# A change to a kernel

A Trainium2 kernel in raw Bass. Each change is traced through the code before it is run; then its result is given, and at the end why.

## The inputs

From the reference program:

~~~python
D_MODEL = 1024
BATCH = 1
SEQ = 256
DEPTH = 1
N_META = 16
CHUNK = 128
META_PAD = (-N_META) % CHUNK
RET_HEADS = 8
RET_DK = 64
RET_DV = 128
RET_QK_W = RET_HEADS * RET_DK
RET_V_W = RET_HEADS * RET_DV
MLA_HEADS = 8
MLA_Q_RANK = 384
MLA_KV_RANK = 256
MLA_NOPE = 64
MLA_ROPE = 32
MLA_DV = 64
MLA_QK = MLA_NOPE + MLA_ROPE
D_FF = ((-(-8 * D_MODEL // 3) + 255) // 256) * 256
ROPE_BASE = 10000.0
RMS_EPS = 1e-6
GN_EPS = 1e-5
SPLIT_SIZES = (RET_QK_W, RET_QK_W, RET_V_W, RET_V_W, MLA_Q_RANK, MLA_KV_RANK, MLA_ROPE, D_MODEL, D_MODEL)
SPLIT_IDX = tuple(int(s) for s in np.cumsum(SPLIT_SIZES)[:-1])
D_IN = int(sum(SPLIT_SIZES))
DEPTH_2 = 2
N_EVEN = (DEPTH_2 + 1) // 2
N_ODD = DEPTH_2 // 2
MIX_W = D_MODEL
A_WIDTH = MIX_W // 2
A_GROUPS = 8
A_GDIM = A_WIDTH // A_GROUPS
B_WIDTH = MIX_W // 2
B_HEADS = 8
B_HDIM = B_WIDTH // B_HEADS
QBLOCK = 128
C_HEADS = 4
C_V = MIX_W // C_HEADS
C_QK = C_V // 2
C_CHUNK = 128
CONV_W = 4
D_FF_2 = 4 * D_MODEL
EPS = 1e-6
def setup_inputs(seed=0):
    out = dict(first_inputs(seed))
    for name, value in second_inputs(seed + 1).items():
        if name != "x":
            out[name + "_2"] = value
    return out
def setup_inputs(seed=0):
    import zlib
    import numpy as np
    out = dict(_drawn_inputs(seed))
    spreads = {}
    factors = {'norm_mix_w': 2.985,
     'ret_gn_w': 6.405,
     'mla_q_norm_w': 8.0,
     'mla_kv_norm_w': 8.0,
     'norm_ffn_w': 3.245,
     'sg_ln_g_2': 3.972,
     'sg_ln_b_2': 8.0,
     'sb_q_norm_g_2': 5.48,
     'sb_k_norm_g_2': 5.459,
     'od_conv_b_2': 8.0,
     'od_i_b_2': 64.0,
     'od_out_norm_g_2': 3.643}
    for name, (base, spread) in spreads.items():
        noise = np.random.default_rng([zlib.crc32(name.encode()), seed]).standard_normal(out[name].shape)
        drawn = base * np.exp(spread * noise) if base else spread * noise
        out[name] = jnp.asarray(drawn.astype(out[name].dtype))
    for name, factor in factors.items():
        out[name] = (out[name] * factor).astype(out[name].dtype)
    return out
~~~

## The kernel

This version passes the check below. Parts that the changes do not touch are left out, as marked.

~~~python
from contextlib import ExitStack
import concourse.bass as bass
from concourse import mybir
F32 = mybir.dt.float32
F32R = mybir.dt.float32r
ALU = mybir.AluOpType
ACT = mybir.ActivationFunctionType
AX_X = mybir.AxisListType.X
P = 128
D = 1024
KT = D // P
S = 256
META = 16
L = S + META
# ... lines 15 to 17 left out
RING = 4
# ... lines 19 to 22 left out
KEY_BLOCKS = [(0, 128), (128, 128), (256, 16)]
# ... lines 24 to 41 left out
PAR_COLS = {}
# ... lines 43 to 52 left out
        self.engine, self.sems, self.step = engine, sems, step
        self.base, self.here, self.i, self.per = {}, {}, None, {}
# ... lines 55 to 57 left out
    def post(self, ins, name):
        ins.then_inc(self.sems[name], 1)
        self.here[name] = self.here.get(name, 0) + 1
        self.engine.wait_ge(self.sems[name], self.value(name))
    def run(self, ins):
        self.post(ins, self.step)
    def enter(self, i, per):
        self.flush()
        self.i, self.per = i, per
# ... lines 67 to 70 left out
        self.here, self.i, self.per = {}, None, {}
# ... lines 72 to 84 left out
def plan_chunks(w):
    chunks, index = [], {}
    def add(name, *parts):
        index[name] = len(chunks)
# ... lines 89 to 124 left out
    half = w["w_ffn_down"][0]
# ... lines 126 to 145 left out
def build(nc, w, params, consts, late, ln_gb, out):
    chunks, index = plan_chunks(w)
# ... lines 148 to 154 left out
    with ExitStack() as ctx:
        def sb(name, shape, dt=F32):
            return ctx.enter_context(nc.sbuf_tensor(name, shape, dt))
        sems = Sems(lambda name: ctx.enter_context(nc.semaphore(name)))
# ... lines 159 to 167 left out
        r_all = sb("r_all", [P, 3, L])
        kr = sb("kr", [P, L])
        small = sb("small", [P, 72])
        reg = {k: sb(k, [P, n]) for k, n in REGION.items()}
        proj = ctx.enter_context(nc.psum_tensor("proj", [P, 4, 512], F32))
        aux = ctx.enter_context(nc.psum_tensor("aux", [P, 4, 512], F32))
        def C(name):
            a, n = CONST_COLS[name]
            return cst[:, a:a + n]
        def V(name, j=0):
            a, _ = PAR_COLS[name]
# ... lines 179 to 183 left out
        def f(name, a, *dims):
            n = 1
            for d in dims:
                n *= d
            ap = reg[name][:, a:a + n]
            if len(dims) == 1:
                return ap
            if len(dims) == 2:
                return ap.rearrange("p (a b) -> p a b", a=dims[0])
            return ap.rearrange("p (a b c) -> p a b c", a=dims[0], b=dims[1])
        def W(part, n, off, kt, cols):
            t = (whi, wlo)[part]
            return t[:, n % RING, off:off + kt * cols].rearrange("p (k n) -> p k n", k=kt)
        def turned(k):
            return proj[:, k - 2, 0:L] if k in (4, 5) else aux[:, k % 6, 0:L]
        query_chunks = (index["uq0"], index["uq1"])
# ... lines 200 to 202 left out
        def by_head(ap):
            heads = ap.rearrange("p (k h c) -> p k h c", k=3, h=4)
            return [heads[:, :, :, 0:64], heads[:, :, :, 64:96]]
        def bc(ap, n):
            return ap[:, None, :].to_broadcast([ap.shape[0], n, ap.shape[1]])
# ... lines 208 to 213 stand in the diff
        gat = small[:, 32:48]
        stat = small[:, 48:54]
        both_gains = small[:, 64:72]
        x_tok = f("f1", 0, 3, D)
        warm = f("f3", 0, P)
# ... lines 219 to 226 left out
        line, gamma = f("f6", 0, LINE)[0:8], f("f6", LINE, LINE)[0:8]
        rel_meta = f("f5", 0, S)
        sd = f("f6", 0, 2, 2, S)
        sd_meta = f("f6", 4 * S, 2, S)
        rows16 = f("f6", 2048, S)[0:16]
        d_sq = f("f2", 0, 8, S)
        free = cst[:, N_CONST:N_CONST + N_FREE]
        dec_pairs = [f("f6", 6 * S, 2, REACH), free.rearrange("p (a t) -> p a t", a=2), f("f1", 2304, 2, REACH)]
        def decays(h):
            ap = dec_pairs[h // 2 % 3][:, h % 2, :]
            return bass.AP(ap.tensor, ap.offset, [ap.ap[0], [P, 2], [1, S]])
# ... lines 238 to 244 stand in the diff
        prob = f("f1", 2048, 2, 2, L)
        pt = (f("f6", 1536, 3, S), cst[:, late_at:late_at + 3 * S].rearrange("p (a t) -> p a t", a=3))
        rows8 = r_all[0:8, 1, 0:S]
        yr = f("f3", 0, 8, S)
        def o_mla(a):
            return free[:, a * S:(a + 1) * S] if a < 3 else kr[:, 0:S]
        def scores_of(h):
            return proj[:, 2:4, :] if h % 2 else aux[:, 0:2, :]
# ... lines 253 to 258 left out
        M0 = dict(tag="m0", n=D_MLP // 256, kt=2, k0=D_FF // P)
        M1 = dict(tag="m1", n=D_MLP // 256, kt=2, k0=D_FF // P + D_MLP // 256)
        loop_first = {d["tag"]: index[d["tag"] + "A0"] for d in (FFN, M0, M1)}
        loop_last = [index[f"{d['tag']}B{d['n'] - 1}"] for d in (FFN, M0, M1)]
# ... lines 263 to 273 stand in the diff
        def ckv_split(a, k):
            flat = v[:, a, 3:8, :].rearrange("p k t -> p (k t)")
            return flat[:, k * L:(k + 1) * L]
        @block.sync
        def _(sp):
            def load(n, i=None):
                if n >= RING:
                    sp.wait_ge(sems["lo_ready"], at(lambda m: m - RING + 1, n, i))
                off = 0
                for part in chunks[n]:
                    src, kt, width = part[:3]
                    c = None if len(part) < 4 else (part[3] if i is None else i * 2 + part[3])
                    dst = raw[:, n % RING, off:off + kt * width].rearrange("p (k n) -> p k n", k=kt)
                    for rows in ((0, P),) if n != in_halves else ((0, P // 2), (P // 2, P)):
                        rows = slice(*rows)
                        sp.dma_start(dst[rows], src(c)[rows]).then_inc(sems[f"raw_landed{n % RING}"], 16)
# ... lines 290 to 292 left out
            for half, x_sem, w_sem in ((0, "x_left", "first_left"), (1, "x_right", "raw_landed0")):
                c = slice(512 * half, 512 * half + 512)
# ... lines 295 to 298 left out
                sp.dma_start(raw[:, 0, 1024 * half:1024 * half + 1024].rearrange("p (k n) -> p k n", k=4),
                             first[:, 4 * half:4 * half + 4]).then_inc(sems[w_sem], 16)
# ... lines 301 to 316 left out
            for d, tag in ((FFN, "ffn"), (M0, "m0"), (M1, "m1")):
# ... lines 318 to 325 left out
                if tag == "ffn":
                    sp.wait_ge(sems["merged"], 1)
                    sp.dma_start(f("f6", 0, 8, P), w["sg_w_2"][0].rearrange("g t s -> t g s")).then_inc(sems["sg_in"], 16)
                    sp.dma_start(f("f6", 1024, 2, 512), ln_gb).then_inc(sems["sg_in"], 16)
# ... lines 330 to 335 left out
        def _(pe):
            mm = nc.tensor.matmul
            def split_mm(o, w_of, x_of, kt, first=True, last=True, skip=False, gate=None):
                ins = None
                for k in range(kt):
                    if gate:
                        gate(k)
                    for j, (a, b) in enumerate(((0, 0), (0, 1), (1, 0))):
                        ins = mm(o, w_of(a, k), x_of(b, k), start=first and k == 0 and j == 0,
                                 stop=last and k == kt - 1 and j == 2, skip_group_check=skip)
                return ins
            def read_out(name):
                pe.wait_ge(sems["proj_free"], order[index.get(name, name)] + 1)
            def begin(n):
                if not isinstance(n, str):
                    pe.wait_ge(sems["lo_ready"], n + 1)
                m = order[n]
                if m >= 2:
                    pe.wait_ge(sems["proj_free"], m - 1)
                return m, 2 * (m % 2)
            def finish(ins):
                ins.then_inc(sems["chunk_used"], 1)
# ... lines 358 to 366 left out
            def project(name, blocks=2, src=u, t0=0, t=L, kt=KT, width=256, m=P, step=P, off=0, gate=None, between=None):
                n = index[name]
                _, b = begin(n)
# ... lines 370 to 376 left out
            def project_tokens(name, width=256, gate=None):
                n = index[name]
                _, b = begin(n)
# ... lines 380 to 412 left out
                    ins = nc.tensor.transpose(turned(k)[:, t:t + m], x_tok[0:m, b, k * P:(k + 1) * P], C("ident")[0:m, 0:m])
# ... lines 414 to 417 left out
            for k0 in (0, 4):
                if k0:
                    pe.wait_ge(sems["lo_ready"], 1)
# ... lines 421 to 449 left out
            for b in range(2):
                for hh in range(2):
                    if b == hh == 0:
                        read_out("rv3")
                    for q in range(4):
                        ins = mm(aux[:, 2 * b + hh, q * P:(q + 1) * P], rv_feat[:, 4 * hh + q, META + b * P:META + (b + 1) * P],
                                 C("centre"), start=True, stop=True)
                    ins.then_inc(sems["rv_turned"], 1)
            pe.wait_ge(sems["rv_tok_ready"], 1)
            for h in range(HEADS):
                p0 = 32 * (h % 4)
                ins = mm(aux[p0:p0 + META, 0, (h // 4) * P:(h // 4 + 1) * P], rv_feat[:, h, 0:META], C("centre"), start=True, stop=True)
            ins.then_inc(sems["rv_turned"], 1)
            n = index["c1"]
            _, b = begin(n)
            split_mm(proj[:, b, 0:S], lambda a, k: W(a, n, 0, KT, 256)[:, k, 0:P], lambda a, k: u[:, a, k, META:L], KT)
            finish(split_mm(proj[:, b + 1, 0:L], lambda a, k: W(a, n, 0, KT, 256)[:, k, P:2 * P], lambda a, k: u[:, a, k, :], KT))
            n2 = index["c2"]
            _, b = begin(n2)
            split_mm(proj[:, b, 0:L], lambda a, k: W(a, n2, 0, KT, 160)[:, k, 0:P], lambda a, k: u[:, a, k, :], KT)
            finish(split_mm(proj[0:96, b + 1, 0:L], lambda a, k: W(a, n2, 0, KT, 160)[:, k, 64:160], lambda a, k: u[:, a, k, :], KT))
# ... lines 471 to 477 left out
            def ret_values(h):
                pe.wait_ge(sems["sd_ready"], h + 1)
                if h >= 2:
                    pe.wait_ge(sems["d_sq_ready"], h - 1)
# ... lines 482 to 492 left out
            read_out("c2")
            mm(aux[0:96, 1, 0:L], C("rot_mla")[64:96, 0:96], akr[64:96, :], start=True, stop=True).then_inc(sems["kr_rotated"], 1)
            pe.wait_ge(sems["rv_tok_ready"], 5)
            ret_scores(0)
            for h in range(HEADS):
# ... lines 498 to 503 left out
                project(f"rg{h}" if h < 4 else f"gm{h - 4}", t0=META, t=S, between=heads)
                if h == 0:
                    _, b = begin("low_norm")
                    pe.wait_ge(sems["low_sq_ready"], 1)
                    for j in range(3):
                        mm(proj[:, b, 0:S], C("ones"), low_sq[:, j * S:(j + 1) * S], start=j == 0, stop=j == 2)
                    for j in range(2):
                        ins = mm(proj[:, b + 1, 0:L], C("ones"), low_sq[:, 3 * S + j * L:3 * S + (j + 1) * L], start=j == 0, stop=j == 1)
                    ins.then_inc(sems["low_sumsq"], 1)
            def query_chunk(j):
                n = index[f"uq{j}"]
                _, b = begin(n)
                for q in range(2):
                    ins = split_mm(proj[:, b, q * S:(q + 1) * S],
                                   lambda a, k: W(a, n, 0, 3, 384)[:, k, q * P:(q + 1) * P],
# ... lines 519 to 546 stand in the diff
                for b in range(2):
                    ins = mm(scores_of(h)[:, b, 0:L], q_all[0:96, h, b * P:(b + 1) * P], k_all[0:96, h, :], start=True, stop=True)
                ins.then_inc(sems["mla_scores"], 1)
            def mla_turn(h):
                pe.wait_ge(sems["mla_exp"], h + 1)
# ... lines 552 to 555 left out
                for j, (t, m) in enumerate(KEY_BLOCKS):
                    for b in range(2):
                        o = aux[:, 2, j * S + b * P:j * S + (b + 1) * P] if j < 2 else aux[0:m, 3, b * P:(b + 1) * P]
                        ins = nc.tensor.transpose(o, prob[:, h % 2, b, t:t + m], C("ident"))
                ins.then_inc(sems["prob_turned"], 1)
            def mla_values(a):
                pe.wait_ge(sems["pt_ready"], 2 * a + 2)
                pe.wait_ge(sems["inv_ready"], a + 1)
                for b in range(2):
                    for e in range(2):
                        inv = inverse[a % 2][:, 2 * e + b:2 * e + b + 1].to_broadcast([P, 64])
                        ins = mm(aux[64 * e:64 * e + 64, 2, b * P:(b + 1) * P], inv, C("ident"), start=True, stop=True)
                ins.then_inc(sems["inv_spread"], 1)
                for j, (t, m) in enumerate(KEY_BLOCKS):
                    for e in range(2):
                        h = 2 * a + e
                        ins = mm(aux[64 * e:64 * e + 64, 3, S:2 * S], v_tok[0:m, j, 64 * h:64 * h + 64], pt[e][0:m, j, :],
                                 start=j == 0, stop=j == 2)
                ins.then_inc(sems["mla_out"], 1)
            def half_chunk(name, j):
                n = index[name]
# ... lines 577 to 583 stand in the diff
                    finish(ins)
            def spread_pair(i):
                m, _ = begin(f"sp{i}")
                for e in range(2):
# ... lines 588 to 606 stand in the diff
                    pe.wait_ge(sems["y_ret_ready"], 2)
                mla_turn(2 * a)
                if a < 3:
                    mla_scores(2 * a + 2)
                half_chunk(first, 0)
# ... lines 612 to 623 left out
            for c in range(2):
                n = index[f"mo{c}"]
                _, b = begin(n)
                for k0, k1 in ((0, 3), (3, 4)):
                    for j in range(4):
                        for k in range(k0, k1):
                            if c == j == 0:
                                pe.wait_ge(sems["y_mla_ready"], k + 1)
                            for s, (x, y) in enumerate(((0, 0), (0, 1), (1, 0))):
                                ins = mm(proj[:, b + j // 2, (j % 2) * S:(j % 2 + 1) * S], W(x, n, 0, 4, 512)[:, k, j * P:(j + 1) * P],
                                         u[:, y, k, META:L], start=k == 0 and s == 0 and j % 2 == 0, stop=k == 3 and s == 2,
                                         skip_group_check=True)
                finish(ins)
            def project_late(names, cut, ready, per=2):
                for k0, k1 in ((0, cut), (cut, KT)):
                    for name in names:
                        n = index[name]
                        b = begin(n)[1] if k0 == 0 else 2 * (order[n] % 2)
                        for j in range(2):
                            for k in range(k0, k1, 2):
                                if name == names[0] and j == 0:
                                    pe.wait_ge(sems[ready], k // per + 1)
                                ins = split_mm(proj[:, b + j, 0:S],
                                               lambda a, q: W(a, n, 0, KT, 256)[:, k + q, j * P:(j + 1) * P],
                                               lambda a, q: v[:, a, k + q, :], 2, first=k == 0, last=k == 6, skip=True)
                        if k1 == KT:
                            finish(ins)
            project_late(["wo0"], 4, "merged_ready")
            for c in range(1, 4):
                project(f"wo{c}", src=v, t=S)
            def hidden_layer(d, norm_no):
                tag, n_h, kt, k0 = d["tag"], d["n"], d["kt"], d["k0"]
                g = loop_first[tag]
                def up(n, k, i=None, gate=None):
                    pe.wait_ge(sems["lo_ready"], at(lambda m: m + 1, n, i))
# ... lines 659 to 669 left out
                def down(n, k, i=None, first=False, last=False):
                    pe.wait_ge(sems["lo_ready"], at(lambda m: m + 1, n, i))
# ... lines 672 to 683 left out
                pe.wait_ge(sems["proj_free"], order[g - 1] if order[g - 1] % 2 else order[g - 1] + 1)
                up(g, 0, gate=by_pair(norm_no))
                pe.wait_ge(sems["proj_free"], order[g - 1] + 1)
# ... lines 687 to 703 left out
                ins = nc.tensor.transpose(aux[:, 2 + g // 4, (g % 4) * P:(g % 4 + 1) * P], f("f6", 0, 8, P)[:, g, :], C("ident"))
# ... lines 705 to 741 left out
            def sb_values(a):
                pe.wait_ge(sems["sb_attn"], a + 1)
                attn = f("f1", 768 * a, 2, 384)
                bank = 2 * (order["yb"] % 2) + a // 2
# ... lines 746 to 763 left out
            _, b = begin("mixed")
# ... lines 765 to 773 left out
            _, b = begin("ya_turn")
# ... lines 775 to 806 left out
                    ins = nc.tensor.transpose(aux[0:4, 1 + j, b * P:(b + 1) * P], gat[:, 8 * b + 4 * j:8 * b + 4 * j + 4], C("ident"))
# ... lines 808 to 812 left out
                ins = nc.tensor.transpose(aux[:, 0, 4 * b:4 * b + 4], rows[0:4, 0, b * P:(b + 1) * P], C("ident")[0:4, 0:4])
# ... lines 814 to 827 left out
            def o_scores(h):
                if h >= 2:
                    pe.wait_ge(sems["o_mean"], h - 1)
                bank = aux[:, h % 2, :]
                mm(bank[:, 0:S], oqk[:, 4 + h, 0:P], oqk[:, h, :], start=True, stop=True)
                mm(bank[:, S:S + P], oqk[:, 4 + h, P:S], oqk[:, h, P:S], start=True, stop=True).then_inc(sems["o_scores"], 1)
# ... lines 834 to 880 left out
            for k in range(KT):
                if k % 2 == 0:
                    pe.wait_ge(sems["final_ready"], k // 2 + 1)
                for b in range(2):
                    bank = proj[:, 2 * b + k // 4, :]
                    ins = nc.tensor.transpose(bank[:, (k % 4) * P:(k % 4 + 1) * P], x2[:, k, b * P:(b + 1) * P], C("ident"))
# ... lines 887 to 889 left out
        def _(eng):
# ... lines 891 to 893 left out
            def split(n, i=None):
                eng.wait_ge(sems[f"raw_landed{n % RING}"], at(lambda m: landed[m], n, i))
                if n >= RING:
                    eng.wait_ge(sems["chunk_used"], at(lambda m: m - RING + 1, n, i))
                wd = width_of(n)
                if n in query_chunks:
                    hi, src = by_kind(whi[:, n % RING, 0:wd]), by_head(raw[:, n % RING, 0:wd])
# ... lines 901 to 904 left out
            def pump(n):
                while done[0] <= min(n + AHEAD, len(chunks) - 1):
                    split(done[0])
                    done[0] += 1
            def root(src, dst, scale, eps_ap, name):
                A.post(act(dst, src, ACT.Sqrt, bias=eps_ap, scale=scale), name)
            def read_out(name):
                eng.wait_ge(sems["proj_free"], order[index.get(name, name)] + 1)
# ... lines 913 to 939 left out
            for name in ("rq0", "rq1", "rk0", "rk1", "rv0", "rv1", "rv2", "rv3", "c0", "c1", "c2"):
                pump(index[name])
                if name == "rk1":
                    A.post(act(small[:, 4:8], par[:, PAR_COLS["decay_meta"][0]:PAR_COLS["decay_meta"][0] + 4], ACT.Exp), "lg_ready")
                if name == "rv0":
                    eng.wait_ge(sems["gamma_arg"], 1)
                    A.post(act(gamma, gamma, ACT.Exp), "gamma_ready")
                    nc.scalar.dma_start(gamma_rows, gamma[:, None, :].to_broadcast([HEADS, COPIES, LINE])).then_inc(sems["gamma_out"], 16)
                    for g in range(2):
                        A.post(act(sd_meta[:, g, :], rel_meta, ACT.Exp, scale=lg_meta[:, g:g + 1]), "dec_meta")
# ... lines 950 to 953 left out
            read_out("c2")
            A.post(act(low_sq, low[:, 0:3 * S + 2 * L], ACT.Square), "low_sq_ready")
            def low_norm(b):
                eng.wait_ge(sems["low_sumsq"], 1)
                root(proj[:, b, 0:S], r_all[:, 1, 0:S], 1.0 / 384, eps, "root_ready")
                root(proj[:, b + 1, 0:L], r_all[:, 2, :], 1.0 / 256, eps, "root_ready")
                for j in range(3):
                    A.post(act(v[:, 0, j, :], acq[:, j, :], ACT.Copy, scale=V("q_norm", j)), "low_hi")
                for j in range(2):
                    A.post(act(ckv_split(0, j), ackv[:, j, :], ACT.Copy, scale=V("kv_norm", j)), "low_hi")
            def ret_squares(h):
                eng.wait_ge(sems["y_ret_part"], h + 1)
                A.post(act(d_sq[:, h, :], aux[:, 2 * (h % 2) + 1, 0:S], ACT.Square), "d_sq_ready")
            for h in range(HEADS):
                name = f"rg{h}" if h < 4 else f"gm{h - 4}"
                pump(index[name])
                b = 2 * (order[index.get(name, name)] % 2)
                if h == 1:
                    low_norm(2 * (order["low_norm"] % 2))
# ... lines 973 to 977 left out
                if h < 4:
                    eng.wait_ge(sems["gate_scaled"], h + 1)
                    A.post(act(proj[:, b:b + 2, 0:S], rg[:, 2 * h:2 * h + 2, :], ACT.Tanh, scale=0.5), "gate_tanh")
                else:
                    read_out(name)
                    t = th_m[:, 2 * (h - 4):2 * (h - 4) + 2, :]
                    A.post(act(t, t, ACT.Tanh, scale=0.5), "gate_tanh")
            ret_squares(HEADS - 1)
            def gate(j):
                read_out(f"gr{j}")
                t = yr[:, 2 * j:2 * j + 2, :]
                A.post(act(t, t, ACT.Tanh, scale=0.5), "gate_tanh")
            def mla_exp(h):
                eng.wait_ge(sems["neg_max"], h + 1)
# ... lines 992 to 998 stand in the diff
                A.post(ins, "mla_exp")
            def y_ret_hi(e):
                eng.wait_ge(sems["chunk_used"], index["uv"] + 1)
                read_out(f"sp{2 * e + 1}")
                heads = slice(4 * e, 4 * e + 4)
                A.post(act(v[:, 0, heads, :], rg[:, heads], ACT.Copy, scale=0.5), "y_ret_hi")
            def mla_factor(a):
                eng.wait_ge(sems["inv_spread"], a + 1)
                A.post(act(o_mla(a), aux[:, 2, 0:S], ACT.Copy), "inv_kept")
            def y_mla_hi(a):
# ... lines 1009 to 1025 stand in the diff
                pump(first)
                if a < 3:
                    mla_exp(2 * a + 2)
                    mla_exp(2 * a + 3)
                if a < 2:
# ... lines 1031 to 1044 left out
            for j in range(4):
                eng.wait_ge(sems["merged"], j + 1)
                A.post(act(v[:, 0, 2 * j:2 * j + 2, :], yr[:, 2 * j:2 * j + 2], ACT.Copy, scale=0.5), "merged_hi")
            def norm(source, gain, norm_no, second=False):
                for c in range(4):
                    if isinstance(source, str):
                        pump(index[f"{source}{min(c + 1, 3)}"])
                        read_out(f"{source}{c}")
# ... lines 1053 to 1055 left out
                    for k in (2 * c, 2 * c + 1):
                        A.post(act(u[:, 0, k, META:L], x2[:, k, :], ACT.Copy, scale=gain(k)), "u_hi")
                    ins = act(f("f2", 0, KT, S)[:, 2 * c:2 * c + 2, :], pair, ACT.Square)
                    if second:
                        A.run(ins)
                        for k in (2 * c, 2 * c + 1):
                            ins = act(f("f3", 0, KT, S)[:, k, :], x2[:, k, :], ACT.Square, scale=V("final", k))
# ... lines 1063 to 1068 left out
                root(aux[:, 0, 0:S], r_all[:, 0, 0:S], 1.0 / D, eps, "root_ready")
            def hidden_layer(d):
                tag, n_h, k0 = d["tag"], d["n"], d["k0"]
                g = loop_first[tag]
                def step(n, k, i=None):
# ... lines 1074 to 1080 left out
                    def buffer_free():
                        if k >= 1:
                            eng.wait_ge(sems["chunk_used"], at(lambda m: m, g + 2 * k - 1, i))
# ... lines 1084 to 1156 left out
            pb = 2 * (order["ya_turn"] % 2)
            A.post(act(v[:, 0, 0:4, :], proj[:, pb:pb + 2, :].rearrange("p a (b t) -> p (a b) t", b=2), ACT.Copy), "y_even_hi")
            for a in range(2):
                eng.wait_ge(sems["sb_out"], a + 1)
                bank = proj[:, 2 * (order["yb"] % 2) + a, :].rearrange("p (b t) -> p b t", b=2)
# ... lines 1162 to 1226 left out
        def _(eng):
# ... lines 1228 to 1233 left out
        def _(eng):
            ve = nc.vector
# ... lines 1236 to 1238 left out
            def tt(o, a, b, op):
                return ve.tensor_tensor(o, a, b, op)
            def stt(o, a, s, b, op0, op1):
                return ve.scalar_tensor_tensor(out=o, in0=a, scalar=s, in1=b, op0=op0, op1=op1)
            def ts(o, a, s, op, s2=None, op2=None):
                return ve.tensor_scalar(o, a, s, s2, op) if op2 is None else ve.tensor_scalar(o, a, s, s2, op, op2)
            def split(n, i=None):
# ... lines 1246 to 1248 left out
                if n in query_chunks:
                    lo, src, hi = by_kind(wlo[:, s, 0:wd]), by_head(raw[:, s, 0:wd]), by_kind(hi32(whi[:, s, 0:wd]))
# ... lines 1251 to 1254 left out
            def pump(n):
                while done[0] <= min(n + AHEAD, len(chunks) - 1):
                    split(done[0])
                    done[0] += 1
            def arrive(name, urgent=False):
                n = index[name]
                if not urgent:
                    pump(n)
                eng.wait_ge(sems["chunk_used"], n + 1)
                return 2 * (order[n] % 2)
            def freed(ins):
# ... lines 1266 to 1302 left out
            B.post(tt(wlo[:, 0, 1024:2048], raw[:, 0, 1024:2048], hi32(whi[:, 0, 1024:2048]), ALU.subtract), "lo_ready")
# ... lines 1304 to 1310 left out
            r1 = r_all[:, 0, :]
            B.post(ve.reciprocal(r1, r1), "rms_ready")
            rq = r1[:, META:L]
            for c in range(2):
                b = arrive(f"rq{c}")
                freed(tt(preq[:, 2 * c:2 * c + 2, :], proj[:, b:b + 2, 0:S], bc(rq, 2), ALU.mult))
            b = arrive("rk0")
            freed(tt(prek[:, 0:2, :], proj[:, b:b + 2, 0:L], bc(r1, 2), ALU.mult))
            eng.wait_ge(sems["q_rotated"], 1)
            rot = aux[:, 0:2, :].rearrange("p a (b t) -> p (a b) t", b=2)
            B.run(tt(q_ret, rot, bc(C("sin_ret")[:, META:L], 4), ALU.mult))
            B.run(tt(preq, preq, bc(C("cos_ret")[:, META:L], 4), ALU.mult))
            B.post(tt(q_ret, q_ret, preq, ALU.add), "q_roped")
            b = arrive("rk1")
            freed(tt(prek[:, 2:4, :], proj[:, b:b + 2, 0:L], bc(r1, 2), ALU.mult))
            eng.wait_ge(sems["lg_ready"], 1)
            eng.wait_ge(sems["line_in"], 32)
            B.run(ts(small[:, 4:7], small[:, 4:7], -1.0, ALU.mult))
            B.run(ts(gamma, line, lg_fwd, ALU.mult))
            B.post(stt(gamma, line, lg_bwd, gamma, ALU.mult, ALU.min), "gamma_arg")
            b = arrive("rv0")
            freed(tt(rv_feat[:, 0:2, :], proj[:, b:b + 2, 0:L], bc(r1, 2), ALU.mult))
            eng.wait_ge(sems["k_rotated"], 1)
            B.run(tt(k_ret, aux[:, :, 0:L], bc(C("sin_ret"), 4), ALU.mult))
            B.run(tt(prek, prek, bc(C("cos_ret"), 4), ALU.mult))
            B.post(tt(k_ret, k_ret, prek, ALU.add), "k_roped")
            for c in range(1, 4):
                b = arrive(f"rv{c}")
                freed(tt(rv_feat[:, 2 * c:2 * c + 2, :], proj[:, b:b + 2, 0:L], bc(r1, 2), ALU.mult))
            b = arrive("c0")
            eng.wait_ge(sems["dec_meta"], 2)
            freed(tt(acq[:, 0:2, :], proj[:, b:b + 2, 0:S], bc(rq, 2), ALU.mult))
            for j in range(4):
                eng.wait_ge(sems["rv_turned"], j + 1)
                B.post(ve.tensor_copy(rv_tok[:, j // 2, 512 * (j % 2):512 * (j % 2 + 1)], aux[:, j, :]), "rv_tok_ready")
            eng.wait_ge(sems["rv_turned"], 5)
            B.post(ve.tensor_copy(rv_meta, aux[:, 0, 0:S].rearrange("p (a t) -> p a t", a=2)), "rv_tok_ready")
            b = arrive("c1")
            B.run(tt(acq[:, 2, :], proj[:, b, 0:S], rq, ALU.mult))
            freed(tt(ackv[:, 0, :], proj[:, b + 1, 0:L], r1, ALU.mult))
            b = arrive("c2")
            B.run(tt(ackv[:, 1, :], proj[:, b, 0:L], r1, ALU.mult))
            freed(tt(akr[64:96, :], proj[64:96, b + 1, 0:L], r1[64:96, :], ALU.mult))
            eng.wait_ge(sems["kr_rotated"], 1)
            krr = kr[64:96, :]
            B.run(tt(krr, aux[64:96, 1, 0:L], C("sin_mla")[64:96, :], ALU.mult))
            B.run(tt(akr[64:96, :], akr[64:96, :], C("cos_mla")[64:96, :], ALU.mult))
# ... lines 1358 to 1364 stand in the diff
                    eng.wait_ge(sems["low_hi"], j + 1)
                    B.run(stt(v[:, 1, j, :], acq[:, j, :], V("q_norm", j), hi32(v[:, 0, j, :]), ALU.mult, ALU.subtract))
                for j in range(2):
                    eng.wait_ge(sems["low_hi"], j + 4)
                    ins = stt(ckv_split(1, j), ackv[:, j, :], V("kv_norm", j), hi32(ckv_split(0, j)), ALU.mult, ALU.subtract)
# ... lines 1370 to 1384 left out
            for h in range(HEADS):
                if h == 1:
                    low_norm()
                if h == 2:
                    low_lo()
                if h < 4:
                    pb = arrive(f"rg{h}")
                    g2 = rg[:, 2 * h:2 * h + 2, :]
                    B.post(tt(g2, proj[:, pb:pb + 2, 0:S], bc(rq, 2), ALU.mult), "gate_scaled")
                    decayed(h + 1)
                    eng.wait_ge(sems["gate_tanh"], h + 1)
                    freed(stt(g2, proj[:, pb:pb + 2, 0:S], 1.0, g2, ALU.add, ALU.mult))
                else:
                    if h + 1 < HEADS:
                        decayed(h + 1)
                    pb = arrive(f"gm{h - 4}")
# ... lines 1401 to 1453 stand in the diff
            def mla_keep(h):
                eng.wait_ge(sems["prob_turned"], h + 1)
                B.post(ve.tensor_copy(pt[h % 2].rearrange("p a t -> p (a t)"), aux[:, 2:4, :].rearrange("p a t -> p (a t)")[:, 0:3 * S]), "pt_ready")
            def mla_out(a):
# ... lines 1458 to 1460 left out
            def gate_part(j):
                b = arrive(f"gr{j}", urgent=True)
                src = proj[:, order[index[f"gr{j}"]] % 2, :].rearrange("p (b t) -> p b t", b=2)
                freed(tt(yr[:, 2 * j:2 * j + 2, :], src, bc(rq, 2), ALU.mult))
            def gated_part(j):
                b = arrive(f"ro{j}", urgent=True)
                src = proj[:, order[index[f"ro{j}"]] % 2, :].rearrange("p (b t) -> p b t", b=2)
                y2 = yr[:, 2 * j:2 * j + 2, :]
                eng.wait_ge(sems["gate_tanh"], 9 + j)
                freed(stt(y2, y2, 1.0, src, ALU.add, ALU.mult))
            def y_ret_part(i):
                eng.wait_ge(sems["gn_spread"], i + 1)
                src = proj[:, order[f"sp{i}"] % 2, :].rearrange("p (b t) -> p b t", b=2)
                freed(tt(rg[:, 2 * i:2 * i + 2], rg[:, 2 * i:2 * i + 2], src, ALU.mult))
            def y_ret_lo(e):
                eng.wait_ge(sems["y_ret_hi"], e + 1)
                heads = slice(4 * e, 4 * e + 4)
# ... lines 1478 to 1484 left out
            B.post(ve.reciprocal(rows8, rows8), "gn_factor")
            pump(index["uv"])
# ... lines 1487 to 1536 left out
            def hidden_layer(d, no, gain=None, norm_no=None):
                tag, n_h, k0 = d["tag"], d["n"], d["k0"]
                g = loop_first[tag]
                def step(n, k, i=None):
# ... lines 1541 to 1547 left out
                    eng.wait_ge(sems["chunk_used"], at(lambda m: m + 1, n, i))
# ... lines 1549 to 1579 left out
                for c in range(4):
                    if c < 3:
                        eng.wait_ge(sems["down_bank"], 3 * no + c + 1)
                    else:
                        eng.wait_ge(sems["chunk_used"], g + 2 * n_h)
# ... lines 1585 to 1627 left out
            B.run(ve.tensor_copy(ident_r, C("ident")))
# ... lines 1629 to 1669 left out
            pb = 2 * (order["mixed"] % 2)
# ... lines 1671 to 1678 left out
            pb = 2 * (order["ya_turn"] % 2)
            freed(tt(v[:, 1, 0:4, :], proj[:, pb:pb + 2, :].rearrange("p a (b t) -> p (a b) t", b=2), hi32(v[:, 0, 0:4, :]), ALU.subtract))
            for a in range(2):
                eng.wait_ge(sems["y_even_hi"], a + 2)
                bank = proj[:, 2 * (order["yb"] % 2) + a, :].rearrange("p (b t) -> p b t", b=2)
# ... lines 1684 to 1834 left out
    one = np.ones((P, P), np.float32)
# ... lines 1836 to 1893 left out
~~~

## The check

Each version is built for the chip and then run in the instruction-level simulator with its race detector on. The run must end, and the outputs must be finite and agree with the reference within bounds. A version can fail by a data race, a semaphore race, a deadlock, NaN or inf, wrong values, a read of memory that it has not written, or a refusal by the build. The simulator fills memory that was never written with NaN and refuses most reads of bytes that still belong to an earlier tile. The race detector takes semaphore waits and drains, with what follows from them, as order. Queue order serves between TensorE's matmuls and transposes, except in the row-tile case below; on another engine it does not order a compute instruction's write after an earlier compute instruction's read, whatever the distance. It also counts as data races, when nothing orders them, two engines on one PSUM bank and 32-partition quadrant, reads included; two matmuls from different row tiles of one tiling mode into one bank and quadrant; and two Pool instructions in which different Q7 cores both read or both write the same 16 partitions, the cores being counted from each operand's start partition. A wait on an engine's compute instruction covers its earlier compute instructions. Most reads of SBUF or PSUM bytes last written under another tensor's name are refused, padding included.

## Change 1, to the kernel above

~~~diff
--- before.py
+++ after.py
@@ -208,6 +208,7 @@
         eps, gn_eps, one = small[:, 0:1], small[:, 1:2], small[:, 2:3]
         lg_meta, lg_fwd, lg_bwd = small[:, 4:6], small[0:8, 6:7], small[0:8, 7:8]
         mx, nb = [[small[:, a + 2 * e:a + 2 * e + 2] for e in range(2)] for a in (20, 24)]
+        low_tok, rq_tok, neg_rq = small[:, 58:61], small[:, 28:30], small[:, 61:63]
         sums, inverse = small[:, 32:48], [small[:, 48 + 4 * e:52 + 4 * e] for e in range(2)]
         r_tok = small[:, 28:30]
         qg8 = small[:, 30:31]
@@ -238,7 +239,7 @@
         rg = f("f4", 0, 8, S)
         th_m = f("f5", 0, 8, S)
         q_all = f("f1", 0, 8, S)
-        q_rope, q_turn = f("f6", S, 2, S), f("f6", 1024, 2, S)
+        q_rope, q_turn, q_cos = f("f6", 0, 2, S), f("f6", 512, 2, S), f("f6", 1024, 2, S)
         k_all = f("f2", 0, 8, L)
         v_feat = f("f3", 0, 4, L)
         v_tok = f("f6", 0, 3, 512)
@@ -263,11 +264,11 @@
         in_loop = set()
         for d in (FFN, M0, M1):
             in_loop |= set(range(loop_first[d["tag"]], loop_first[d["tag"]] + 2 * d["n"]))
-        shared_turns = {index["rg0"]: ["low_norm"], index["uk"]: ["uk2", "rot"], index["uv"]: ["uv2"],
+        shared_turns = {index["rg0"]: ["low_norm"], index["uq1"]: ["rot"], index["uk"]: ["uk2"],
                         index["gr1"]: ["sp0", "sp1"], index["gr3"]: ["sp2", "sp3"], index["sv1"]: ["mixed", "ya_turn", "yb"]}
         turns_of_banks = []
         for n in range(len(chunks)):
-            if n not in in_loop:
+            if n not in in_loop and n != index["uv"]:
                 turns_of_banks.append(n)
                 turns_of_banks += shared_turns.get(n, [])
         order = {n: j for j, n in enumerate(turns_of_banks)}
@@ -519,28 +520,36 @@
                                    lambda a, k: v[:, a, k, :], 3)
                 finish(split_mm(proj[:, b + 1, 0:S], lambda a, k: W(a, n, 0, 3, 384)[:, k, 256:384],
                                 lambda a, k: v[:, a, k, :], 3))
-            def low_rank(name):
-                n = index[name]
+            def keys():
+                n = index["uk"]
                 for c in range(4):
                     if c % 2 == 0:
-                        b = begin(n if c == 0 else f"{name}2")[1]
+                        b = begin("uk2" if c else n)[1]
                     ins = split_mm(proj[:, b + c % 2, 0:L], lambda a, k: W(a, n, 0, 2, 512)[:, k, c * P:(c + 1) * P],
                                    lambda a, k: ckv_split(a, k), 2)
-                    if c < 3:
-                        ins.then_inc(sems[f"{name}_mm"], 1)
+                    if c == 1:
+                        ins.then_inc(sems["first_keys"], 1)
                 finish(ins)
+            def values(b, bank):
+                n = index["uv"]
+                t, m = KEY_BLOCKS[b]
+                return split_mm(proj[0:m, bank, :], lambda a, k: ckv_split(a, k)[:, t:t + m], lambda a, k: W(a, n, 0, 2, 512)[:, k, :], 2)
             pe.wait_ge(sems["low_done"], 1)
+            for b in range(2):
+                mm(aux[:, 3, b:b + 1], r_all[0:1, 1, b * P:(b + 1) * P], C("ones")[0:1, 0:1], start=True, stop=True)
+            for b, (t, m) in enumerate(KEY_BLOCKS):
+                ins = mm(aux[0:m, 3, 2 + b:3 + b], r_all[0:1, 2, t:t + m], C("ones")[0:1, 0:1], start=True, stop=True)
+            ins.then_inc(sems["low_turned"], 1)
             query_chunk(0)
+            query_chunk(1)
             for h in range(HEADS):
                 pe.wait_ge(sems["d_sq_ready"], h + 1)
                 ins = mm(aux[0:8, 0, 0:S], C("pick8")[:, 7 - h:15 - h], d_sq[:, h, :], start=h == 0, stop=h == HEADS - 1)
             ins.then_inc(sems["gn_var"], 1)
-            query_chunk(1)
-            low_rank("uk")
-            read_out("uq1")
             _, b = begin("rot")
+            pe.wait_ge(sems["q_kept"], 2)
             mm(proj[:, b, :], C("rot_mla"), q_rope, start=True, stop=True).then_inc(sems["q_mla_rotated"], 1)
-            low_rank("uv")
+            keys()
             def mla_scores(h):
                 if h >= 2:
                     pe.wait_ge(sems["mla_exp"], h - 1)
@@ -577,7 +586,7 @@
                 tokens, t0 = (u, META) if name[0] == "g" else (v, 0)
                 if j == 0:
                     pe.wait_ge(sems["lo_ready"], n + 1)
-                    pe.wait_ge(sems["proj_free"], max(order[n] - 1, order["uv2"] + 1))
+                    pe.wait_ge(sems["proj_free"], max(order[n] - 1, order["uk2"] + 1))
                 ins = split_mm(proj[:, order[n] % 2, j * S:(j + 1) * S], lambda a, k: W(a, n, 0, KT, 256)[:, k, j * P:(j + 1) * P],
                                lambda a, k: tokens[:, a, k, t0:t0 + S], KT)
                 if j:
@@ -588,19 +597,19 @@
                     h = 2 * i + e
                     ins = mm(proj[:, m % 2, e * S:(e + 1) * S], C("ident")[0:8, h:h + 1].to_broadcast([8, P]), rows8, start=True, stop=True)
                 ins.then_inc(sems["gn_spread"], 1)
+            pe.wait_ge(sems["lo_ready"], index["uv"] + 1)
+            read_out("uk")
+            values(0, 2)
+            values(1, 3).then_inc(sems["v_rows"], 1)
+            read_out("uk2")
+            finish(values(2, 0))
             pe.wait_ge(sems["gn_root"], 1)
             pe.wait_ge(sems["q_mla_roped"], 1)
             pe.wait_ge(sems["kr_copied"], 1)
             mla_scores(0)
-            read_out("uv")
+            pe.wait_ge(sems["v_tok_ready"], 1)
             mla_scores(1)
-            read_out("uv2")
-            for b, (t, m) in enumerate(KEY_BLOCKS):
-                for q in range(4):
-                    o = aux[:, 2 + b, q * P:(q + 1) * P] if b < 2 else proj[0:m, order[index["gr1"]] % 2, q * P:(q + 1) * P]
-                    ins = nc.tensor.transpose(o, v_feat[:, q, t:t + m], C("ident"))
-            ins.then_inc(sems["v_turned"], 1)
-            pe.wait_ge(sems["v_tok_ready"], 1)
+            pe.wait_ge(sems["v_tok_ready"], 2)
             for a in range(4):
                 first, second = f"gr{2 * a}" if a < 2 else f"ro{2 * a - 4}", f"gr{2 * a + 1}" if a < 2 else f"ro{2 * a - 3}"
                 if a == 2:
@@ -992,7 +1001,7 @@
                 if h >= 2:
                     eng.wait_ge(sems["prob_turned"], h - 1)
                 for b in range(2):
-                    ins = act(prob[:, h % 2, b, :], scores_of(h)[:, b, 0:L], ACT.Exp, bias=nb[h % 2][:, b:b + 1], scale=96.0 ** -0.5,
+                    ins = act(prob[:, h % 2, b, :], scores_of(h)[:, b, 0:L], ACT.Exp, bias=nb[h % 2][:, b:b + 1], scale=rq_tok[:, b:b + 1],
                               accum_out=sums[:, 2 * h + b:2 * h + b + 1])
                     if b == 0:
                         A.run(ins)
@@ -1009,17 +1018,37 @@
                 eng.wait_ge(sems["chunk_used"], index["gr3"] + 1)
                 eng.wait_ge(sems["o_mla_ready"], a + 1)
                 A.post(act(u[:, 0, a, META:L], o_mla(a), ACT.Copy), "y_mla_hi")
+            def query_part(j):
+                n = index[f"uq{j}"]
+                eng.wait_ge(sems["chunk_used"], n + 1)
+                pb = 2 * (order[n] % 2)
+                A.run(act(q_rope[:, j, :], proj[:, pb + 1, 0:S], ACT.Copy))
+                for e in range(2):
+                    half = slice(64 * e, 64 * e + 64)
+                    ins = act(q_pairs[0:64, e, 2 * j:2 * j + 2, :], proj[half, pb, :].rearrange("p (a t) -> p a t", a=2), ACT.Copy)
+                    if e == 0:
+                        A.run(ins)
+                A.post(ins, "q_kept")
+            q_pairs = q_all.rearrange("p (a e) t -> p e a t", e=2)
             pump(index["uq0"])
+            query_part(0)
+            query_part(1)
             pump(index["uq1"])
             eng.wait_ge(sems["gn_var"], 1)
-            read_out("uq1")
             A.post(act(rows8, aux[0:8, 0, 0:S], ACT.Sqrt, bias=gn_eps[0:8], scale=1.0 / P), "gn_root")
+            eng.wait_ge(sems["low_tok"], 1)
+            eng.wait_ge(sems["q_mla_roped"], 1)
+            eng.wait_ge(sems["v_rows"], 1)
+            for b in range(2):
+                ins = act(v_tok[:, b, :], proj[:, 2 + b, :], ACT.Copy, scale=low_tok[:, b:b + 1])
+                if b == 0:
+                    A.run(ins)
+            A.post(ins, "v_tok_ready")
+            eng.wait_ge(sems["chunk_used"], index["uv"] + 1)
+            A.post(act(v_tok[0:META, 2, :], proj[0:META, 0, :], ACT.Copy, scale=low_tok[0:META, 2:3]), "v_tok_ready")
+            mla_exp(0)
             pump(index["uk"])
-            mla_exp(0)
             mla_exp(1)
-            eng.wait_ge(sems["v_turned"], 1)
-            A.run(act(v_tok[:, 0:2, :], aux[:, 2:4, :], ACT.Copy))
-            A.post(act(v_tok[0:META, 2, :], proj[0:META, order[index["gr1"]] % 2, :], ACT.Copy), "v_tok_ready")
             pump(index["uv"])
             for a in range(4):
                 first, second = index["gr0"] + 2 * a, index["gr0"] + 2 * a + 1
@@ -1358,7 +1387,6 @@
             B.post(tt(krr, krr, akr[64:96, :], ALU.add), "kr_roped")
             def low_norm():
                 eng.wait_ge(sems["root_ready"], 3)
-                B.run(ve.reciprocal(r_all[:, 1, 0:S], r_all[:, 1, 0:S]))
                 freed(ve.reciprocal(r_all[:, 2, :], r_all[:, 2, :]))
             def low_lo():
                 for j in range(3):
@@ -1401,53 +1429,47 @@
                     freed(tt(th_m[:, 2 * (h - 4):2 * (h - 4) + 2, :], proj[:, pb:pb + 2, 0:S], bc(rq, 2), ALU.mult))
                 y_part(h)
             auxh = aux[:, :, :].rearrange("p a (b t) -> p (a b) t", b=2)
-            def query_part(j):
-                pb = arrive(f"uq{j}", urgent=True)
-                rkq = r_all[:, 1, 0:S]
-                B.run(tt(q_rope[:, j, :], proj[:, pb + 1, 0:S], rkq, ALU.mult))
+            def key_part(half):
+                if half == 0:
+                    eng.wait_ge(sems["first_keys"], 1)
+                else:
+                    eng.wait_ge(sems["chunk_used"], index["uk"] + 1)
+                b = 2 * (order["uk2" if half else index["uk"]] % 2)
                 for e in range(2):
-                    half = slice(64 * e, 64 * e + 64)
-                    src = proj[half, pb, :].rearrange("p (a t) -> p a t", a=2)
-                    ins = tt(q_pairs[0:64, e, 2 * j:2 * j + 2, :], src, bc(rkq[half], 2), ALU.mult)
+                    ins = tt(k_pairs[0:64, e, 2 * half:2 * half + 2, :], proj[64 * e:64 * e + 64, b:b + 2, 0:L],
+                             bc(rkv[64 * e:64 * e + 64, :], 2), ALU.mult)
                     (freed if e else B.run)(ins)
-            def low_part(name, c, write):
-                n = index[name]
-                if c < 3:
-                    eng.wait_ge(sems[f"{name}_mm"], c + 1)
-                else:
-                    eng.wait_ge(sems["chunk_used"], n + 1)
-                ins = write(c, proj[:, 2 * (order[n if c < 2 else f"{name}2"] % 2) + c % 2, 0:L])
-                (freed if c % 2 else B.run)(ins)
-            def key_part(c, bank):
-                B.run(tt(k_all[0:64, 2 * c, :], bank[0:64], rkv[0:64, :], ALU.mult))
-                return tt(k_all[0:64, 2 * c + 1, :], bank[64:128], rkv[64:128, :], ALU.mult)
-            def value_feat(c, bank):
-                return tt(v_feat[:, c, :], bank, rkv, ALU.mult)
             rkv = r_all[:, 2, :]
-            q_pairs = q_all.rearrange("p (a e) t -> p e a t", e=2)
-            query_part(0)
+            k_pairs = k_all.rearrange("p (a e) t -> p e a t", e=2)
+            eng.wait_ge(sems["low_turned"], 1)
+            B.run(ve.tensor_copy(low_tok[0:META, 2:3], aux[0:META, 3, 4:5]))
+            B.post(ve.tensor_copy(low_tok[:, 0:2], aux[:, 3, 2:4]), "low_tok")
+            B.run(ve.reciprocal(rq_tok, aux[:, 3, 0:2]))
+            B.run(ts(neg_rq, rq_tok, -(96.0 ** -0.5), ALU.mult))
+            B.post(ts(rq_tok, rq_tok, 96.0 ** -0.5, ALU.mult), "rq_tok")
             pump(index["uq0"])
-            query_part(1)
-            pump(index["uq1"])
-            for c in range(4):
-                low_part("uk", c, key_part)
+            eng.wait_ge(sems["q_kept"], 1)
+            B.post(ve.memset(small[:, 63:64], 0.0), "proj_free")
+            eng.wait_ge(sems["q_kept"], 2)
+            B.post(ve.memset(small[:, 63:64], 0.0), "proj_free")
+            B.run(tt(q_cos, q_rope, bc(C("cos_mla")[:, META:L], 2), ALU.mult))
             eng.wait_ge(sems["q_mla_rotated"], 1)
             rotated = proj[:, 2 * (order["rot"] % 2), :].rearrange("p (a t) -> p a t", a=2)
             freed(tt(q_turn, rotated, bc(C("sin_mla")[:, META:L], 2), ALU.mult))
-            B.run(tt(q_rope, q_rope, bc(C("cos_mla")[:, META:L], 2), ALU.mult))
+            key_part(0)
             q_quads = q_all.rearrange("p (j i) t -> p i j t", i=4)
             for i in range(4):
                 part = slice(32 * i, 32 * i + 32)
-                ins = tt(q_quads[64:96, i], q_turn[part], q_rope[part], ALU.add)
+                ins = tt(q_quads[64:96, i], q_turn[part], q_cos[part], ALU.add)
                 if i < 3:
                     B.run(ins)
             B.post(ins, "q_mla_roped")
-            for c in range(4):
-                low_part("uv", c, value_feat)
+            key_part(1)
+            pump(index["uq1"])
             def mla_max(h):
                 eng.wait_ge(sems["mla_scores"], h + 1)
                 B.run(ve.reduce_max(mx[h % 2], scores_of(h)[:, :, 0:L], AX_X))
-                B.post(ts(nb[h % 2], mx[h % 2], -(96.0 ** -0.5), ALU.mult), "neg_max")
+                B.post(tt(nb[h % 2], mx[h % 2], neg_rq, ALU.mult), "neg_max")
             def mla_inverse(a):
                 eng.wait_ge(sems["mla_exp"], 2 * a + 2)
                 B.post(ve.reciprocal(inverse[a % 2], sums[:, 4 * a:4 * a + 4]), "inv_ready")
~~~

### Trace

1. The hunks in order, without judgement.
 - Names: `low_tok` is `small` 58:61, `rq_tok` is 28:30 and `neg_rq` is 61:63.
 - `q_rope`, `q_turn`, `q_cos` now lie in f6 at 0, 512 and 1024.
 - `shared_turns`: `rot` follows `uq1`, `uk2` follows `uk`, and `uv` has no turn.
 - PE: `low_rank` becomes `keys` and `values`. One-row matmuls into aux bank 3 post `low_turned`; `query_chunk(1)` moves before the variance sum.
 - `half_chunk` waits on `uk2` instead of `uv2`.
 - PE values: token-major into proj banks 2, 3 and 0; the transposes of `v_feat` go.
 - ACT: the Exp scale is `rq_tok`; `query_part` moves to ACT and posts `q_kept`; `v_tok` is written from proj.
 - DVE: the reciprocal of `r_all[:, 1]` goes; `key_part` has two halves; `low_tok`, `rq_tok` and two memsets are added; `nb` uses `neg_rq`.

2. Do the new columns of `small` collide? `mx` fills 20:24, `nb` 24:28, `qg8` 30:31, `sums` 32:48 and `inverse` 48:56. `both_gains` starts at 64. The new slices and column 63 miss all of these. `r_tok` shares 28:30 under another printed name, but both are slices of one tensor, `small`.

3. Do the turn numbers fit the hard-coded banks? Taking the chunks in the order the engines consume them, rq0 to c2 are 0 to 10, rg0 is 11, low_norm 12, rg1 to rg3 are 13 to 15, and gm0 to gm3 are 16 to 19. Then uq0 = 20, uq1 = 21, rot = 22, uk = 23, uk2 = 24, gr0 = 25, gr1 = 26. Thus uk has banks 2 and 3, and uk2 has 0 and 1. `read_out("uk")` precedes `values(0, 2)` and `values(1, 3)`, and `read_out("uk2")` precedes `values(2, 0)`. The constants match.

4. Does each turn get one `proj_free`? uq0 and uq1 get the two memset posts after `q_kept` 1 and 2. rot gets `freed(tt(q_turn...`. uk and uk2 get the `freed` at e = 1 of each `key_part`. That makes five for five. For gr0 the wait is max(24, 25) = 25, which means that uk2 has been read.

5. The one-row matmuls come next on PE: `mm(aux[:, 3, b:b + 1], r_all[0:1, 1, ...], ...)`. They write aux bank 3, columns 0 to 4, all partitions for four of the five. The only printed wait directly before them is `pe.wait_ge(sems["low_done"], 1)`. The operands hold: row 1 has the root, since its reciprocal is gone, and row 2 has the inverse. Who used aux bank 3 last?

6. ACT reads `aux[:, 2 * (h % 2) + 1, 0:S]` in `ret_squares(h)`. For h = 6 that is bank 1; for h = 7 it is bank 2·1 + 1 = 3. So the centred output of the last retention head sits in bank 3, columns 0 to 255, which include columns 0 to 4. ACT reads it after `eng.wait_ge(sems["y_ret_part"], 8)` and then posts the eighth `d_sq_ready`.

7. Does PE reach the new matmuls only after that read? The body of `heads` and the end of `ret_values` are left out, so the ordering has to come from what is printed.
 - `ret_values(h)` waits `d_sq_ready` h − 1 for h ≥ 2; for h = 7 that is 6, so head 5's square is done. It says nothing of head 7.
 - No call stands between the last head iteration and `query_chunk(0)` except the definitions, `low_done` and the new matmuls. Head 7's value matmuls are therefore issued inside the loop.
 - On DVE, `pb = arrive("gm3")` waits for gm3's `chunk_used`, and only then does `y_part(7)` run. A PE wait on `d_sq_ready` 8 before gm3's finish would stop the kernel, so no such wait can be hidden in `heads`.
 - The begin of gm3 asks `proj_free` 18, which is also about earlier turns.

8. Could `low_done` itself stand for head 7? Its post is in lines left out. It guards `v` and `ckv_split`, which `low_lo()` writes at h == 2, ahead of `y_part(2)`. The second ACT wait in `low_lo`, `low_hi` j + 4, is met at h = 1 on ACT. On the printed structure the post comes five heads before `y_part(7)`.

9. One schedule: PE finishes gm3 and goes on at once, since `low_done` is long met, and writes bank 3 with five tiny matmuls. Meanwhile DVE is only then released by gm3's `chunk_used`, does `th_m`, then `y_part(7)`; ACT follows with `Square` on aux bank 3. Nothing orders PE's write against ACT's read. The old code's first aux write was `gn_var` into bank 0, behind `pe.wait_ge(sems["d_sq_ready"], h + 1)` up to 8; that wait still stands, but after the new matmuls. The Trainium skill's PSUM page says that a TensorE write and a ScalarE read of one bank and quadrant must be guarded by a semaphore. Columns 0 to 4 of head 7 would also be overwritten before they are squared.

10. The rest, briefly. `q_rope` lies over `sd`; ACT writes it after uq0's `chunk_used`, so PE's reads of `sd` are complete. `v_tok` covers `q_rope`, `q_turn` and `q_cos`, and ACT waits `q_mla_roped` first. `k_all` lies over `d_sq`; `first_keys` comes after the variance matmuls on PE. `rows8` overwrites row 0 of `r_all[:, 1]` after `gn_var`, which follows the one-row matmuls.

11. Softmax algebra: `rq_tok` is 96^-0.5 over the root and `neg_rq` its negative, both per query token; the rotation and the products are linear in that factor. `nb = mx * neg_rq` fits the Exp scale. ACT reads `rq_tok` after `neg_max`, which DVE posts later. The two 16-row reads use only partitions 0:16, which are written.

12. Liveness: `key_part(0)` needs uk, two chunks past uq0, split after `pump(uq0)`; ACT waits `v_rows` after `pump(uq1)`, and uv is two past uq1. Both need AHEAD of at least 2; its value is left out, so this stays open. `mla_scores(1)` into proj 2:4 waits `v_tok_ready` 1, and gr1's bank 0 waits `v_tok_ready` 2; both close.

13. Weighing: the write to aux bank 3 ahead of `d_sq_ready` 8 is unordered with head 7's ACT read on the printed code, whatever the timing. A wrong head 7 would be a consequence of it, and the look-ahead depth is a mere possibility. The forecast is a data race on aux bank 3, between the one-row matmuls and the last retention head's read.

Verdict before the run: it fails with a data race (chance of passing: 6 in 100).

### Result

The version failed with a data race.

~~~text
PsumBankConflict: PSUM bank conflict (core 0): PE WRITE(aux) and the earlier PE WRITE(aux) both use PSUM bank 7, partitions 0-31, and nothing orders them: the earlier instruction is PE instruction #1017 and engine PE is only synchronized with PE instructions through #968. PSUM collision: two Tensor Engine matmuls from different row tiles (stationary operands at SBUF partitions 96 and 0, tiling mode 32x128) write the same PSUM bank quadrant (partitions 0-127 and 0-127) without ordering. The PE array runs different row tiles of one tiling mode concurrently; on trn2 this is NRT error 1004 (PSUM_COLLISION) at 4 or more fp32 columns per matmul and silently wrong sums at 1-2 columns.
Prior Instruction I-1491 :  PE Matmult wait:S[d_sq_ready]>=6 out=[dt.float32@aux_set+1536:[[2048, 128], [1, 256]]] in=[dt.float32@f6_set+222464:[[2304, 16], [1, 256]], dt.float32@f1_set+303232:[[3136, 16], [1, 128]]] start_tensor_calc=True stop_tensor_calc=False tile_size=(32, 128) tile_position=(96, 0) 
Current Instruction I-1519 :  PE Matmult wait:S[low_done]>=1 out=[dt.float32@aux_set+1536:[[2048, 128], [1, 1]]] in=[dt.float32@cst_set+128:[[2798, 1], [1, 1]], dt.float32@r_all_set+272:[[816, 1], [1, 128]]] start_tensor_calc=True stop_tensor_calc=True tile_size=(32, 128) tile_position=(0, 0) 
~~~

## Trying a fix

Steps 5 to 9 found the missing order. The message names its PE pair: I-1491, tile position (96, 0), is head 7's write to bank 3 behind `d_sq_ready` 6; I-1519, position (0, 0), is the first one-row matmul. A wait for `d_sq_ready` 8 must precede `low_turned`.

~~~diff
--- before.py
+++ after.py
@@ -536,4 +536,6 @@
                 return split_mm(proj[0:m, bank, :], lambda a, k: ckv_split(a, k)[:, t:t + m], lambda a, k: W(a, n, 0, 2, 512)[:, k, :], 2)
             pe.wait_ge(sems["low_done"], 1)
+            query_chunk(0)
+            pe.wait_ge(sems["d_sq_ready"], HEADS)
             for b in range(2):
                 mm(aux[:, 3, b:b + 1], r_all[0:1, 1, b * P:(b + 1) * P], C("ones")[0:1, 0:1], start=True, stop=True)
@@ -541,5 +543,4 @@
                 ins = mm(aux[0:m, 3, 2 + b:3 + b], r_all[0:1, 2, t:t + m], C("ones")[0:1, 0:1], start=True, stop=True)
             ins.then_inc(sems["low_turned"], 1)
-            query_chunk(0)
             query_chunk(1)
             for h in range(HEADS):
~~~

The eighth square follows head 7's matmuls and is the last read of bank 3, so both orders close. Its producers need only gm3, and `query_chunk(0)` needs no `low_turned`, so no cycle arises. The matmuls still precede `gn_var`, hence `rows8` cannot overwrite the root first. Open risks are AHEAD, which must be at least 2, and a fault in the new ACT and DVE parts that this one hid. Chance of passing: 77 in 100.

The patched version passed the check.

The pass confirms that the added wait is enough and that no deadlock or second fault follows; no chip ran the patched version. It cures the fault, but `query_chunk(1)` now also waits for head 7's square. That I-1491 is "head 7's write", and that its square covers it, rests on left-out lines. "A wait for `d_sq_ready` 8 must precede `low_turned`" is inexact: a wait between the bank 3 writes and that post would precede it too and order nothing that matters. The wait has to precede the first of those writes, and a bank released earlier would need a smaller count.

## Why change 1 failed

The rule, in the task's check: queue order does not serve between different row tiles of one tiling mode on one bank and quadrant. Before the change, the next printed write to `aux` bank 3 was a transpose of `v_feat`, behind the variance loop's last `d_sq_ready` wait. On a chip, the Trainium skill's PSUM page measures silently wrong sums at one or two columns and error 1004 from four.

The trace in hindsight. Steps 5 to 9 decided it: right bank, right late producer, right missing `d_sq_ready`. Step 13 names "the last retention head's read" as the partner, while the message pairs two PE writes. The row-tile rule was never tested, though `p0 = 32 * (h % 4)` is printed. The ACT read is a further conflict on the same bank that the printed lines support; the message does not name it, and the wait for count 8 orders it too.

Step 7's count 6 for head 7 agrees with I-1491's wait. Step 8 rested on the left-out post of `low_done`. Step 12's doubt about `AHEAD` is settled for this kernel: the patched version ends, with the `pump` calls of both engines unchanged.

To carry over. When new matmuls reuse a PSUM bank, find its earlier PE writers as well as its last reader, and not only the last writer: I-1491 has `stop_tensor_calc=False`, so it opens an accumulation group and does not close it. If two matmuls run in different row tiles of one tiling mode and write one quadrant of the bank, PE queue order does not separate the writes, and a wait that covers the earlier matmul or an explicit drain is needed.
